# A change to a kernel

A Trainium2 kernel in Tile. Each change is traced through the code before it is run; then its result is given, and at the end why.

## The inputs

From the reference program:

~~~python
D_MODEL = 2048
BATCH = 1
SEQ = 256
DEPTH = 1
DEC_BATCH = 8
DEC_SEQ = 1
PAST_LEN = 2048
PAGE_SIZE = 128
N_META = 16
D_SSM = D_MODEL // 2
SSM_GROUP = 16
N_SSM_GROUPS = D_SSM // SSM_GROUP
SSM_STATE = 64
HEAD_DIM = 64
N_HEADS = (D_MODEL - D_SSM) // HEAD_DIM
N_KV_HEADS = 4
Q_PER_KV = N_HEADS // N_KV_HEADS
D_ATTN = N_HEADS * HEAD_DIM
D_KV = N_KV_HEADS * HEAD_DIM
D_IN = D_SSM + D_ATTN + 2 * D_KV
WINDOW = 128
BLOCK = 128
ROPE_THETA = 10000.0
D_FF = 5632
CONV_W = 3
EPS = 1e-6
NEG = -1e30
kernel_name = "hymba_s5_swa_convffn_step"
_first_inputs = setup_inputs
_narrow_inputs = setup_inputs
~~~

The reference program's inputs, by name, type and shape:

~~~text
x_prompt: float32 [1, 256, 2048]
x_sample: float32 [8, 1, 2048]
cache_k: float32 [1, 8, 128, 4, 64]
cache_v: float32 [1, 8, 128, 4, 64]
state_ssm_re: float32 [1, 8, 64, 64]
state_ssm_im: float32 [1, 8, 64, 64]
state_conv: float32 [1, 8, 2, 11264]
meta_tokens: float32 [16, 2048]
norm_mix_g: float32 [1, 2048]
w_in: float32 [1, 2048, 2560]
q_norm_g: float32 [1, 64]
k_norm_g: float32 [1, 64]
attn_sinks: float32 [1, 16]
lam_re: float32 [1, 64, 64]
lam_im: float32 [1, 64, 64]
log_dt: float32 [1, 64]
ssm_b_re: float32 [1, 64, 64, 16]
ssm_b_im: float32 [1, 64, 64, 16]
ssm_c_re: float32 [1, 64, 16, 64]
ssm_c_im: float32 [1, 64, 16, 64]
ssm_d: float32 [1, 64, 16]
w_glu: float32 [1, 1024, 1024]
b_glu: float32 [1, 1024]
ssm_out_g: float32 [1, 1024]
attn_out_g: float32 [1, 1024]
w_out: float32 [1, 2048, 2048]
norm_ffn_g: float32 [1, 2048]
w_up: float32 [1, 2048, 11264]
conv_w: float32 [1, 3, 11264]
conv_b: float32 [1, 11264]
w_down: float32 [1, 5632, 2048]
~~~

## The kernel

This version passes the check below. Parts that the changes do not touch are left out, as marked.

~~~python
import math
from contextlib import ExitStack, nullcontext
import numpy as np
import concourse.bass as bass
import concourse.tile as tile
from concourse import mybir
from concourse.masks import make_identity
F32 = mybir.dt.float32
FR = mybir.dt.float32r
BF = mybir.dt.bfloat16
I32 = mybir.dt.int32
AF = mybir.ActivationFunctionType
OP = mybir.AluOpType
AX = mybir.AxisListType
PSUM = bass.MemoryType.PSUM
D = 2048
DFF = 5632
NPT = 272
NS = 8
T = NPT + NS
C0 = 14
NR = T - C0
NY = NR - 2
CH = 4
NCH = NPT // CH
UC = NS + NCH + NS
SC_ = NCH + NS
PAST = 2048
EPS = 1e-6
NEG = -1e30
MAGIC = 12582912.0
TWO_PI = 6.283185
# ... lines 33 to 35 left out
def rope_tables():
    half = 32
    inv = (10000.0 ** (-np.arange(half) * 2.0 / 64)).astype(np.float32)
    pos = np.concatenate([np.arange(NPT), np.full(NS, PAST)]).astype(np.float32)
    ang = (pos[:, None] * inv[None, :]).astype(np.float32).astype(np.float64)
    c = np.cos(ang).T.astype(np.float32)
    s = np.sin(ang).T.astype(np.float32)
    return (np.ascontiguousarray(np.concatenate([c, c, c, c], 0)),
            np.ascontiguousarray(np.concatenate([-s, s, -s, s], 0)))
VLEN = {"vec0": dict(norm_mix_g=16, norm_ffn_g=16, ssm_out_g=8, attn_out_g=8, b_glu=8, qk=4, sinks=16, sinkcol=1),
# ... lines 46 to 48 left out
VOFF = {}
# ... lines 50 to 54 left out
def body(ctx, tc, I, O, dbg=None):
    nc = tc.nc
    dbg = dbg or {}
    V, A, G, PE = nc.vector, nc.scalar, nc.gpsimd, nc.tensor
    def tt(o, a, b, op, eng=V):
        return eng.tensor_tensor(o, a, b, op=op)
    def add(o, a, b, eng=V):
        return tt(o, a, b, OP.add, eng)
    def sub(o, a, b, eng=V):
        return tt(o, a, b, OP.subtract, eng)
    def mul(o, a, b, eng=V):
        return tt(o, a, b, OP.mult, eng)
    const = ctx.enter_context(tc.tile_pool(name="const", bufs=1))
    keep = ctx.enter_context(tc.tile_pool(name="keep", bufs=1))
    wpool = ctx.enter_context(tc.tile_pool(name="wpool", bufs=3))
    small = ctx.enter_context(tc.tile_pool(name="small", bufs=2))
    dram = ctx.enter_context(tc.tile_pool(name="dram", bufs=1, space=bass.MemoryType.DRAM))
    order = ctx.enter_context(ExitStack())
    order.enter_context(tc.manual_schedule(engines={PE.engine}))
    def pool(st, name, side="left", bufs=1, **kw):
        if "space" not in kw:
            kw["side"] = side
        return st.enter_context(tc.tile_pool(name=name, bufs=bufs, reuse_waits="tile", **kw))
    vt = {}
    def vload(p, a, eng, tag=None):
        vt[a] = p.tile([128, sum(VLEN[a].values())], F32, name=a, tag=tag or a)
        eng.dma_start(vt[a], I[a])
    def vsl(name):
        a, o, n = VOFF[name]
        return vt[a][:, o:o + n]
    def vcol(name, i=0):
        return vsl(name)[:, i:i + 1]
# ... lines 87 to 89 left out
    Vc0 = ap.tile([128, 4, 256], F32, name="Vc0")
# ... lines 91 to 96 left out
    xT = stp.tile([128, 16, T], F32, name="xT")
    xs = stp.tile([128, 8, T], F32, name="xs")
    ident = const.tile([128, 128], F32)
    make_identity(nc, ident)
    ones = const.tile([128, 128], F32)
    V.memset(ones, 1.0)
    cvec = const.tile([128, 2], F32)
# ... lines 104 to 106 left out
    identb = ap.tile([128, 128], BF, name="identb")
    G.tensor_copy(identb, ident)
    mf = stp.tile([128, 256], F32, name="mf")
    maskb = {}
    for nm in ("A", "B"):
        G.memset(mf, 0.0)
        lo, hi = (0, 16) if nm == "A" else (0, 128)
        keys2 = slice(hi, hi + 128)
        lag = 16 if nm == "A" else 128
        G.affine_select(out=mf[:, lo:hi], in_=mf[:, lo:hi], pattern=[[1, hi]], compare_op=OP.is_ge, fill=NEG,
# ... lines 117 to 119 left out
        mb = ap.tile([128, 256], BF, name=f"mask{nm}")
        G.tensor_copy(mb, mf)
        maskb[nm] = mb
    maskM = ap.tile([2, 16, 16], F32, name="maskM")
# ... lines 124 to 126 left out
    xh = xgp.tile([128, 16, T], FR)
    xl = xgp.tile([128, 16, T], FR)
    rsb = xgp.tile([128, T], F32)
# ... lines 130 to 134 left out
    def rsqrt(dst, v, n, w):
        t = small.tile([128, 64], F32, name="rq_t")[:n, :w]
        d = dst
        V.tensor_scalar(d.bitcast(I32), v.bitcast(I32), -0.5, 1597463007.0, op0=OP.mult, op1=OP.add)
        for _ in range(3):
            mul(t, v, d)
            V.scalar_tensor_tensor(t, t, -0.5, d, op0=OP.mult, op1=OP.mult)
            r = V.scalar_tensor_tensor(d, t, 1.5, d, op0=OP.add, op1=OP.mult)
        return r.ins
    gate = [None]
    gate_a = [None]
    def row_rstd(sqs, n, width, dst, ps):
        ch = (0, 128, n - 128)
        vs = small.tile([128, 3], F32, name="rs_v")
# ... lines 149 to 151 left out
        rs = small.tile([128, 3], F32, name="rs_r")
        dg = small.tile([128, 3, 128], F32, name="dg", bufs=1)
        with tc.high_priority():
            V.tensor_scalar(vs, ps[:, 500:503], 1.0 / width, EPS, op0=OP.mult, op1=OP.add)
            rsqrt(rs, vs, 128, 3)
            gate[0] = mul(dg, ident[:, None, :].to_broadcast([128, 3, 128]), rs[:, :, None].to_broadcast([128, 3, 128])).ins
        yield
        PE.matmul(ps[:, 0:384], ones, dg.rearrange("p a b -> p (a b)"), start=True, stop=True)
        A.copy(dst[:, :256], ps[:, :256])
        A.copy(dst[:, 256:], ps[:, 640 - n:384])
        yield
    UD = ((1, 1, 0), (2, 1, 0), (1, 1, 0), (0, 2, 0), (0, 1, 1), (1, 1, 0), (0, 1, 0), (0, 0, 0))
    SD = ((1, 0), (1, 1), (1, 1), (1, 1), (1, 1), (1, 0), (0, 1), (1, 1))
    OA = ((1, 1, 1), (1, 0, 2), (2, 0, 1), (1, 0, 2), (1, 0, 1), (2, 0, 1), (1, 1, 1), (1, 1, 1))
    def wload(wv, k0, nk, c0, width):
        w = wpool.tile([128, 1024 // width, width], F32, name="w", tag="w", bufs=3)
        nc.sync.dma_start(w[:, :nk, :], wv[:, k0:k0 + nk, c0:c0 + width])
        return w
    def wsplit(w, nk, width):
        wh = wpool.tile([128, 1024 // width, width], FR, name="wh", tag="wh", bufs=2)
        wl = wpool.tile([128, 1024 // width, width], FR, name="wl", tag="wl", bufs=2)
        with tc.high_priority():
            A.copy(wh[:, :nk, :], w[:, :nk, :])
            sub(wl[:, :nk, :], w[:, :nk, :], wh[:, :nk, :].bitcast(F32))
        return wh, wl
    plan, raw, parts = [], [], []
    def wget(n):
        while len(raw) < min(n + 4, len(plan)):
            raw.append(wload(*plan[len(raw)]))
        while len(parts) < min(n + 2, len(plan)):
            b = len(parts)
            parts.append(wsplit(raw[b], plan[b][2], plan[b][4]))
            raw[b] = None
        return parts[n]
    def mm3(ps, wh, wl, xh, xl, st, sp):
        PE.matmul(ps, wh, xh, start=st, stop=False)
        PE.matmul(ps, wh, xl, start=False, stop=False)
        PE.matmul(ps, wl, xh, start=False, stop=sp)
    def project(wv, kts, c0, xh, xl, cols, evac, pool=None, width=128, tag="acc", step=8, hold=False):
        n = cols.stop - cols.start
        nm, nk = width // 128, 1024 // width
        base, K = len(plan), len(kts)
        nb = -(-K // nk)
        b0s = [b * nk for b in range(nb)] if K % nk == 0 else [b * nk for b in range(nb - 1)] + [K - (K - (nb - 2) * nk) // 2]
        ends = b0s[1:] + [K]
        for b0, b1 in zip(b0s, ends):
            plan.append((wv, kts[b0][0], b1 - b0, c0, width))
        def steps():
            ps = [(pool or acc).tile([128, 512], F32, name=f"acc{m}", tag=tag) for m in range(nm)]
            for b, (b0, b1) in enumerate(zip(b0s, ends)):
                ks = kts[b0:b1]
                wh, wl = wget(base + b)
                for m in range(nm):
                    for j, (_, xk) in enumerate(ks):
                        c = slice(m * 128, (m + 1) * 128)
                        mm3(ps[m][:, :n], wh[:, j, c], wl[:, j, c], xh[:, xk, cols], xl[:, xk, cols],
                            b0 + j == 0, b0 + j == len(kts) - 1)
                        last = b0 + j == len(kts) - 1 and m == nm - 1
                        if (j + 1) % step == 0 and not last:
                            yield
            if hold:
                yield
            for m in range(nm):
                r = evac(m, ps[m][:, :n])
                if r is not None:
                    yield from r
            yield
        return steps()
    def run(g):
        for _ in g:
            pass
    def chain(*gs):
        for g in gs:
            yield from g
    def stream(units, prev=None):
        for g in units:
            if prev:
                next(prev)
            next(g)
            if prev:
                run(prev)
            yield
            next(g)
            yield
            prev = g
        run(prev)
        yield
    def slices(g, n=1):
        for _ in range(n):
            with tc.issue_after(gate[0]) if gate[0] else nullcontext():
                with tc.issue_after(gate_a[0]) if gate_a[0] else nullcontext():
                    next(g, None)
    buf = keep.tile([128, 16, NR], F32, name="buf")
# ... lines 245 to 250 left out
    vx = keep.tile([128, 256], F32, name="vx")
    vM, vS, kS = vx[0:16], vx[32:40], vx[64:72]
    vA = keep.tile([128, 256], F32, name="vA")
    vB = keep.tile([128, 256], F32, name="vB")
    rq = keep.tile([128, 49], F32, name="rq")
    nrq = keep.tile([128, 49], F32, name="nrq")
    nsk = keep.tile([128, 16], F32, name="nsk")
    V.tensor_scalar(nsk, vsl("sinks"), -1.0, None, op0=OP.mult)
    sel = keep.tile([128, 35], F32, name="sel")
# ... lines 260 to 263 left out
    P = pp.tile([128, 40, 32], F32, name="P")
# ... lines 265 to 267 left out
        def new():
            nxt[0] += 1
            return P[:, nxt[0] - 1, :]
        def rnd(o, a, scale=None):
            if scale is None:
                V.tensor_scalar(o, a, MAGIC, MAGIC, op0=OP.add, op1=OP.subtract)
            else:
                V.tensor_scalar(o, a, scale, MAGIC, op0=OP.mult, op1=OP.add)
                V.tensor_scalar(o, o, MAGIC, None, op0=OP.subtract)
# ... lines 277 to 311 left out
    def prm_tables():
        t0 = pp.tile([128, 32, 16], F32, name="t0")
        t1 = pp.tile([128, 32, 5], F32, name="t1")
# ... lines 315 to 322 left out
        io = pp.tile([128, 16], F32, name="io")
        G.iota(io, pattern=[[1, 16]], base=0, channel_multiplier=0, allow_small_or_imprecise_dtypes=True)
        tmp = pp.tile([128, 32, 16], F32, name="tmp")
        yield
# ... lines 327 to 337 left out
        for h in range(0, 32, 8):
            r8 = slice(h, h + 8)
            sn8, cs8 = snT[:, r8], csT[:, r8]
            add(sn8.rearrange("p r (a b) -> p r a b", b=16), t1[:, r8, :, None].to_broadcast([128, 8, 5, 16]),
# ... lines 342 to 376 left out
    def prm_trig():
        for h in range(0, 32, 8):
            r8 = slice(h, h + 8)
            sn8, cs8 = snT[:, r8], csT[:, r8]
            A.activation(cs8, sn8, AF.Abs)
            A.activation(cs8, cs8, AF.Sin, scale=-TWO_PI, bias=cvec[:, 1:2])
            A.activation(sn8, sn8, AF.Sin, scale=TWO_PI)
            yield
    def prm_maps():
        w1 = pq.tile([128, 8, 4, 16], F32, name="w1")
        w2 = pq.tile([128, 8, 4, 16], F32, name="w2")
# ... lines 388 to 395 left out
        for h in range(0, 32, 8):
            r_ = slice(h, h + 8)
            Br, Bi = BB[:, r_, 0, 3, :], BB[:, r_, 1, 3, :]
            c, d = (crci[:, k, r_, None].to_broadcast([128, 8, 16]) for k in range(2))
# ... lines 400 to 426 left out
        for h in range(0, 32, 8):
            r_ = slice(h, h + 8)
            pr, pi = (PW[:, k, r_, None, :].to_broadcast([128, 8, 16, 4]) for k in range(2))
            Rb, Nb = (z[:, r_, :, None].to_broadcast([128, 8, 16, 4]) for z in (R0, N0))
# ... lines 431 to 442 left out
    def b8(x):
        return x[:, :, None].to_broadcast([128, 32, 8])
    sq = stp.tile([128, 4, T], F32, name="sq")
    sq2 = pp.tile([128, 2, T], F32, name="sq2")
    w_in = I["w_in"].rearrange("(k p) n -> p k n", p=128)
    kts16 = [(k, k) for k in range(16)]
    kvb = [big.tile([128, 2, 512], F32, name=f"kvb{m}", tag="big") for m in range(2)]
    kv_ps = [kvb[m // 2][:, m % 2, :T] for m in range(4)]
    NF = 6
    chunks = ((0, 2), (2, 2), (4, 4), (8, 4), (12, 4))
    kw = {}
    def kv_loads(to):
        for b in range(2 * len(kw), min(to, 16), 2):
            for k, m in chunks:
                if k == b:
                    nc.sync.dma_start(xT[:, k:k + m, :], I["x_t"][:, k:k + m, :])
            kw[b] = wload(w_in, b, 2, 2048, 512)
            if b == 0:
                vload(pp, "vec1", nc.scalar)
    def x_sums(k, m):
        if k == 0:
            A.activation(sq2, xT[:, 0:m, :], AF.Square)
        else:
            A.activation(sq[:, :m], xT[:, k:k + m, :], AF.Square)
            for j in range(0, m, 2):
                add(sq2, sq2, sq[:, j:j + 2])
    prm = prm_small()
    def x_parts(k, m):
        ch = slice(k, k + m)
        A.copy(xh[:, ch, :], xs[:, ch, :])
        sub(xl[:, ch, :], xs[:, ch, :], xh[:, ch, :].bitcast(F32))
    for k, m in chunks:
# ... lines 475 to 483 left out
        for b in range(k, k + m, 2):
            kv_loads(b + 6)
            wp = wsplit(kw[b], 2, 512) if k >= NF else None
            for j in range(2):
                for f in range(4):
                    cc = slice(f * 128, (f + 1) * 128)
                    if k < NF:
                        PE.matmul(kv_ps[f], kw[b][:, j, cc], xs[:, b + j, :], start=b + j == 0, stop=False)
# ... lines 492 to 500 left out
    rs1 = row_rstd([sq2[:, 0], sq2[:, 1]], T, D, rsb, one.tile([128, 512], F32, name="rps", tag="one"))
    qg = pool(qg_ctx, "qg")
    vload(qg, "vec3", nc.sync)
    vload(const, "vec2", nc.sync)
    nc.sync.dma_start(Vc0, I["cache_v"][0:4].rearrange("b k d -> k b d"))
    st_ctx.close()
    ssm_ctx = ExitStack()
    sp = pool(ssm_ctx, "ssm", "right")
    SO = sp.tile([128, 2, 9, 32], F32, name="SO")
    csT = sp.tile([128, 32, 80], F32, name="csT")
    snT = sp.tile([128, 32, 80], F32, name="snT")
    PW = sp.tile([128, 2, 32, 4], F32, name="PW")
    crci = sp.tile([128, 2, 32], F32, name="crci")
    mg4 = sp.tile([128, 32], F32, name="mg4")
    ah0 = sp.tile([128, 2, 32, 8], F32, name="ah0")
    mask = sp.tile([128, SC_], F32, name="mask")
    sdp = sp.tile([128, 8], F32, name="sdp")
# ... lines 518 to 521 left out
    h0T = vsl("h0").rearrange("p (i r b) -> p i r b", i=2, b=8)
    run(prm)
    prm = prm_tables()
    kvr = qg.tile([128, 4, T], F32, name="kvr")
    uus = [xgp.tile([128, CH, UC], F32, name=f"uu{i}", bufs=1) for i in range(1)]
# ... lines 527 to 529 left out
    ud = dram.tile([8, CH, 16, 8, UC], F32, name="ud")
    yd = dram.tile([8, 128, 2, 2, SC_], F32, name="yd")
    def u_evac(i):
        def ev(_, ps):
            uu = uus[0]
            mul(uu[:, :, NS:NS + NCH].rearrange("p j c -> p c j"), ps[:, :NPT].rearrange("p (c j) -> p c j", j=CH),
                rsb[:, :NPT].rearrange("p (c j) -> p c j", j=CH))
            mul(uu[:, 0, 0:NS], ps[:, NPT:T], rsb[:, NPT:T])
            G.tensor_copy(uu[:, CH - 1, NS + NCH:UC], uu[:, 0, 0:NS])
            for j in range(CH):
                nc.sync.dma_start(ud[i, j].rearrange("h r c -> r h c"), uu[:, j, :])
        return ev
    qk = qg.tile([128, 4, T], F32, name="qk")
    def rot(ps, n):
        s = small.tile([128, T], F32, name="rope_s", tag="ta")[:, :n]
        for q in range(4):
            gate_a[0] = A.copy(s[32 * q:32 * q + 32, :], ps[32 * (q ^ 1):32 * (q ^ 1) + 32, :]).ins
        return s
    def squares(ps):
        n = ps.shape[1]
        s = small.tile([128, T], F32, name="sqr_s", tag="tb")[:, :n]
        A.activation(s, ps, AF.Square)
        return s
    def new_values(t, c, n=4):
        for b in range(n):
            nc.gpsimd.dma_start(t[0:1, b, :], vS[c + b:c + b + 1, :])
    def kv_chain():
        for i, (tab, g) in enumerate((("cos", 0), ("sin", 1), ("cos", 2), ("sin", 3))):
            V.scalar_tensor_tensor(qk[:, i, :], vsl(tab), vcol("qk", g), rsb, op0=OP.mult, op1=OP.mult)
        kss = one.tile([128, 512], F32, name="kss", tag="one")
        vts = []
        for m in range(2):
# ... lines 562 to 569 left out
            v = qg.tile([128, T], F32, name=f"v_t{m}")
            mul(v, kvr[:, 2 + m, :], rsb)
            vts.append(v)
        ks4 = qg.tile([4, T], F32, name="ks4")
# ... lines 574 to 576 left out
        ktp = one.tile([128, 512], F32, name="ktp", tag="one")
        kv_ = small.tile([128, 3, 4], F32, name="kv_")
# ... lines 579 to 583 left out
        kr = small.tile([128, 3, 4], F32, name="kr")
# ... lines 585 to 587 left out
        for m in range(2):
            for i, (c, n) in enumerate(kch):
                kb = kbs[m, i] = qg.tile([128, 2, 64], F32, name=f"kb{m}{i}")
                G.tensor_copy(kb[:n], kr[:n, i, 2 * m:2 * m + 2, None].to_broadcast([n, 2, 64]))
        for m in range(2):
            vp = one.tile([128, 4, 128], F32, name="vp", tag="one")
# ... lines 594 to 598 left out
        nc.sync.dma_start(O["vp"], vB)
        nc.sync.dma_start(O["vs"][:, 127, :], vS)
        new_values(Vc0, 0)
        for m in range(2):
            kbp = one.tile([128, 512], F32, name="kbp", tag="one")
            for i, (c, n) in enumerate(kch):
                PE.matmul(kbp[:, c:c + n], kbs[m, i][:n].rearrange("p a b -> p (a b)"), ident[:n, :n], start=True, stop=True)
            yield
            mul(kT[:, m, :], kT[:, m, :], kbp[:, :T])
# ... lines 608 to 612 left out
        ksp = one.tile([128, 512], F32, name="ksp", tag="one")
# ... lines 614 to 616 left out
        A.copy(kS, ksp[:8, :256])
        nc.sync.dma_start(O["ks"][:, 127, :], kS)
        yield
    qss = msc.tile([128, 512], F32, name="qss", tag="msc")
    qsq, qro = {}, {}
    def q_evac(f):
        def ev(_, ps):
            s = squares(ps)
            r = rot(ps, NR)
            mul(qT[:, f, :], ps, qk[:, 0, C0:T])
            yield
            mul(r, r, qk[:, 1, C0:T])
            add(qT[:, f, :], qT[:, f, :], r)
            PE.matmul(qss[:16, :NR], sel[:, 15 - 2 * f:31 - 2 * f], s, start=f == 0, stop=f == 7)
        return ev
    w_out = I["w_out"].rearrange("(k p) n -> p k n", p=128)
    w_glu = I["w_glu"].rearrange("(k p) n -> p k n", p=128)
    k8 = [(k, k) for k in range(8)]
    ah = ap.tile([128, 8, NR], FR, name="ah")
    al = ap.tile([128, 8, NR], FR, name="al")
    osq = ap.tile([128, NR], F32, name="osq")
    def oa_evac(f):
        def ev(_, ps):
            s = small.tile([128, T], F32, name="oas", tag="ta")[:, :NR]
            mul(s, ps, ors)
            add(x2[:, f, :], x2[:, f, :], s)
        return ev
    qs_ = stream([project(w_in, kts16, 1024 + f * 128, xh, xl, slice(C0, T), q_evac(f), hold=True) for f in range(8)])
    us = stream([project(w_in, kts16, i * 128, xh, xl, slice(0, T), u_evac(i), hold=True) for i in range(8)])
    wget(-1)
    for f in range(4):
        A.copy(kvr[:, f, :], kv_ps[f])
    kvc = kv_chain()
    for i in range(16):
# ... lines 651 to 655 left out
        if i >= 2:
            slices(prm, 1)
    run(kvc)
    run(prm)
    run(qs_)
    run(prm)
    QC = (("A", 2, 128), ("B", 130, 128), ("M", 0, 2))
    def q_norm():
        q16 = qg.tile([16, NR], F32, name="q16")
        mul(q16, qss[:16, :NR], rsb[:16, C0:T])
        mul(q16, q16, rsb[:16, C0:T])
        qd = qg.tile([16, 8, 16], F32, name="qd")
        mul(qd, q16[:, NR - 8:NR, None].to_broadcast([16, 8, 16]), ident[:16, None, :16].to_broadcast([16, 8, 16]))
        yield
        qtp = msc.tile([128, 512], F32, name="qtp", tag="msc")
        qv = small.tile([128, 49], F32, name="qv")
        for i, (_, c, n) in enumerate(QC):
            PE.transpose(qtp[:, 16 * i:16 * i + 16], q16[:, c:c + 128], ident[:16, :16])
        PE.matmul(qtp[:, 48:49], qd.rearrange("p a b -> p (a b)"), ones[:16, 0:1], start=True, stop=True)
        with tc.high_priority():
            V.tensor_scalar(qv, qtp[:, 0:49], 1.0 / 64, EPS, op0=OP.mult, op1=OP.add)
# ... lines 677 to 682 left out
    next(us)
    run(qn)
    qg_ctx.close()
    pp_ctx.close()
    sp2 = pool(ssm_ctx, "ssm2", "right")
    BB = sp2.tile([128, 32, 2, CH, 16], F32, name="BB")
    CZ = sp2.tile([128, 32, 2, 16], F32, name="CZ")
    CC = sp2.tile([128, 32, 2, 16, CH], F32, name="CC")
# ... lines 691 to 696 left out
    Qb = sm.tile([128, 8, 2, 2, 4], F32, name="Qb")
# ... lines 698 to 703 left out
    def att_out(f, src, c, n):
        m = src.shape[1]
        for a in range(m):
            g = vcol("attn_out_g", f + a)
            A.activation(ah[:, f + a, c:c + n], src[:, a], AF.Copy, scale=g)
            V.scalar_tensor_tensor(al[:, f + a, c:c + n], src[:, a], g, ah[:, f + a, c:c + n].bitcast(F32),
                                   op0=OP.mult, op1=OP.subtract)
        z = small.tile([128, T], F32, name="osqt", tag="tb")[:, :m * n].rearrange("p (a b) -> p a b", a=m)
# ... lines 712 to 717 left out
    def att_out_all(o, c, n):
        g = sm.tile([128, 8, n], F32, name=f"gs{n}")
        mul(g, o, vsl("attn_out_g")[:, :, None].to_broadcast([128, 8, n]))
        A.copy(ah[:, :, c:c + n], g)
        sub(al[:, :, c:c + n], g, ah[:, :, c:c + n].bitcast(F32))
        q = sm.tile([128, 8, n], F32, name=f"gq{n}")
        mul(q, o, o)
        V.tensor_reduce(osq[:, c:c + n], q.rearrange("p f b -> p b f"), axis=AX.X, op=OP.add)
    def att_group(nm, kv):
# ... lines 727 to 730 left out
        sps = big.tile([128, 2, 2, 256], F32, name="sps", tag="big")
        for b in range(2):
            PE.matmul(sps[:, b, :, :nk], identb, maskb[nm][:, None, :nk].to_broadcast([128, 2, nk]), start=True, stop=False)
        for r in range(4):
            h = 4 * kv + r
            p = slice(64 * (h % 2), 64 * (h % 2) + 64)
            PE.matmul(sps[:, r % 2, r // 2, :nk], qT[p, h // 2, q0:q0 + 128], kd[p, kv, k0:k0 + nk], start=False, stop=r >= 2)
        st = aw.tile([128, 8, 4], F32, name="st")
# ... lines 739 to 749 left out
        P = aw.tile([128, 4, 256], F32, name="P", bufs=1)
# ... lines 751 to 762 left out
        ppt = big.tile([128, 2, 4, 128], F32, name="ppt", tag="big")
# ... lines 764 to 766 left out
        for bi, (c, n, vv) in enumerate(blocks):
            pt = aw.tile([128, 4, 128], F32, name="pt")
# ... lines 769 to 771 left out
        ops = msc.tile([128, 2, 128], F32, name="ops", tag="msc")
# ... lines 773 to 778 left out
    def att_sample():
        ssp = one.tile([128, 8, 2, 8], F32, name="ssp", tag="one")
        def pair(name):
            return sm.tile([128, 512], F32, name=name, tag="kv", bufs=3)
        Vc1 = []
        for c in (0, 4):
            KTs = []
            for b in (c, c + 2):
                KT = pair("KT").rearrange("p (t b k) -> p t b k", t=2, b=2)
# ... lines 788 to 791 left out
            for b in range(4):
                for t in range(2):
                    PE.matmul(ssp[:, c + b, t, :], KTs[b // 2][:, t, b % 2, :], Qb[:, c + b, t].rearrange("p a b -> p (a b)"),
                              start=True, stop=True)
        for b in (4, 6):
            Vc1.append(pair("Vc1").rearrange("p (b d) -> p b d", b=2))
            nc.gpsimd.dma_start(Vc1[-1], I["cache_v"][b:b + 2].rearrange("b k d -> k b d"))
        sT = sm.tile([128, 128], F32, name="sT")
        A.copy(sT, ssp.rearrange("p a b c -> p (a b c)"))
# ... lines 801 to 803 left out
        s2 = one.tile([128, 128], F32, name="s2", tag="one")
        PE.transpose(s2, sT, ident)
        sst = sm.tile([128, 8], F32, name="sst")
# ... lines 807 to 812 left out
        Ps = sm.tile([128, 128], F32, name="Ps")
# ... lines 814 to 820 left out
        p2 = one.tile([128, 128], F32, name="p2", tag="one")
        PE.transpose(p2, Ps, ident)
        PTs = sm.tile([128, 8, 2, 8], F32, name="PTs")
        A.copy(PTs.rearrange("p a t b -> p (a t b)"), p2)
        yield
        osp = one.tile([128, 2, 8, 8], F32, name="osp", tag="one")
        for c in (0, 4):
            if c:
                yield
            for b in range(4):
                for t in range(2):
                    PE.matmul(osp[:, t, c + b, :], (Vc1[b // 2][:, b % 2] if c else Vc0[:, b])[:, 128 * t:128 * t + 128], PTs[:, c + b, t], start=True, stop=True)
        oS = sm.tile([128, 8, 8], F32, name="oS")
        for s_ in range(2):
            for par in range(2):
                A.copy(oS[64 * par:64 * par + 64].rearrange("p (t s a) b -> p t s a b", t=2, s=2)[:, :, s_],
                       osp[64 * s_:64 * s_ + 64, :, :, 4 * s_ + par:4 * s_ + 4:2].rearrange("p t b a -> p t a b"))
        yield
        att_out_all(oS, NR - 8, 8)
        yield
    def att_meta():
        mps = [p.tile([2, 8, 16], F32, name="mps", tag=n) for p, n in ((one, "one"), (msc, "msc"))]
        for h in range(16):
            p = slice(64 * (h % 2), 64 * (h % 2) + 64)
            PE.matmul(mps[h % 2][:, h // 2, :], qT[p, h // 2, 0:2], kd[p, h // 4, 0:16], start=True, stop=True)
        mS = small.tile([128, T], F32, name="mS", tag="ta")[:2, :256].rearrange("p (h k) -> p h k", k=16)
        mst = aw.tile([2, 4, 16], F32, name="mst", bufs=1)
        def b16(x):
            return x[:, :, None].to_broadcast([2, 16, 16])
        rm = rq[:2, 32:48].rearrange("p (a b) -> p a b", b=2)
        for b in range(2):
            mul(mS.rearrange("p (a b) k -> p a b k", b=2)[:, :, b], mps[b], rm[:, :, b, None].to_broadcast([2, 8, 16]))
        add(mS, mS, maskM)
        mm, ms, md, mr = (mst[:, i, :] for i in range(4))
        V.tensor_reduce(mm, mS, axis=AX.X, op=OP.max)
        tt(mm, mm, sinks[:2, :], OP.max)
        sub(mS, mS, b16(mm))
        A.activation(mS, mS, AF.Exp)
        sub(ms, sinks[:2, :], mm)
        A.activation(ms, ms, AF.Exp)
        yield
        V.tensor_reduce(md, mS, axis=AX.X, op=OP.add)
        add(md, md, ms)
        V.reciprocal(mr, md)
        mul(mS, mS, b16(mr))
        yield
        mtp = one.tile([16, 16, 2], F32, name="mtp", tag="one")
        for h in range(16):
            PE.transpose(mtp[:, h, :], mS[:, h, :], ident[:2, :2])
        mT = aw.tile([16, 16, 2], F32, name="mT", bufs=1)
        A.copy(mT, mtp)
        yield
        mop = one.tile([128, 8, 2], F32, name="mop", tag="one")
        for kv in range(4):
            for par in range(2):
                PE.matmul(mop[64 * par:64 * par + 64, 2 * kv:2 * kv + 2, :], vM[:, 64 * kv:64 * kv + 64],
                          mT[:, 4 * kv + par:4 * kv + 4:2, :], start=True, stop=True)
        oM = sm.tile([128, 8, 2], F32, name="oM")
        A.copy(oM, mop)
        att_out_all(oM, 0, 2)
        yield
    gs_ = [att_group(nm, kv) for nm in ("A", "B") for kv in range(4)]
    sg, mg = att_sample(), att_meta()
    def side(k):
        for _ in range(k):
            if next(mg, 1) == 1:
                next(sg, None)
    trig = prm_trig()
    slices(trig, 4)
    next(gs_[0])
    next(us)
    next(gs_[0])
    for i in range(1, 9):
        if i < 8:
            next(gs_[i])
        for _ in range(UD[i - 1][0]):
            next(us)
        side(SD[i - 1][0])
        next(gs_[i - 1])
        if i < 8:
            next(gs_[i])
        slices(prm, 1)
        for _ in range(UD[i - 1][1]):
            next(us)
        next(gs_[i - 1])
        slices(prm, 3)
        for _ in range(UD[i - 1][2]):
            next(us)
        side(SD[i - 1][1])
    run(us)
    for g in (mg, sg, prm, trig):
        run(g)
    tc.keep_in_program_order(nc.gpsimd.dma_start(O["ks"][:, 0:127, :], I["cache_k"][:, 1:, :]))
    tc.keep_in_program_order(nc.gpsimd.dma_start(O["vs"][:, 0:127, :], I["cache_v"][:, 1:, :]))
    aw_ctx.close()
    pq_ctx.close()
    xg_pool.close()
    sw = pool(ssm_ctx, "ssmw", "right", bufs=2)
    C0s = [sw.tile([128, 4, 2, 2, 16], F32, name=f"C0b{i}", bufs=1) for i in range(2)]
    kzs = [sw.tile([128, 2 * CH - 1, 16], F32, name=f"kz{i}", bufs=1) for i in range(2)]
    eye = small.tile([128, 16], F32, name="eye", tag="rq_t")
    eyed = sw.tile([128, 8, 16], F32, name="eyed", bufs=1)
    V.tensor_reduce(eye, ident.rearrange("p (b h) -> p h b", h=16), axis=AX.X, op=OP.add)
    mul(eyed, eye[:, None, :].to_broadcast([128, 8, 16]), sdp[:, :, None].to_broadcast([128, 8, 16]))
    for t in (*C0s, *kzs):
        G.memset(t, 0.0)
    SO4 = SO.rearrange("p c b r -> p c r b")
    Li, U2, FIR, lpk = {}, {}, {}, {}
    d0 = sw.tile([128, 32, SC_], F32, name="d0", bufs=1)
    mul(d0, mg4[:, :, None].to_broadcast([128, 32, SC_]), mask[:, None, :].to_broadcast([128, 32, SC_]))
    S = [sw.tile([128, 2, 4, SC_ + NS + 1], F32, name=f"S{i}", bufs=1) for i in range(2)]
    for t in S:
        G.memset(t[:, :, :, NS:NS + 1], 0.0)
    def ssm_load(i):
        r4 = slice(4 * i, 4 * i + 4)
        U2[i] = sw.tile([128, 8, UC], F32, name="U2", bufs=3)
        for x in range(2):
            nc.sync.dma_start(U2[i][64 * x:64 * x + 64], ud[i].rearrange("j h r c -> (j h) r c"))
        for g in range(2):
            q = slice(64 * g, 64 * g + 64)
            A.copy(C0s[i % 2][q, :, :, g, :], CZ[q, r4])
    def bmap(i, r):
        return BB[:, 4 * i + r].rearrange("p c j h -> p (c j h)")
    def ssm_in(i):
        Li[i] = sw.tile([128, 4, 128], F32, name="Li")
        lpk[i] = big.tile([128, 2, 4, 128], F32, name="lps", tag="big")
        lps = lpk[i][:, 0]
        for r in range(4):
            PE.transpose(lps[:, r, :], bmap(i, r), ident)
        ktp = lpk[i][:, 1, 0, 0:64].rearrange("p (j h) -> p j h", h=16)
        for c in range(2):
            for r in range(4):
                PE.matmul(ktp[32 * r:32 * r + 32].rearrange("p j h -> p (j h)"), C0s[i % 2][:, r, c].rearrange("p g h -> p (g h)"),
                          bmap(i, r)[:, 64 * c:64 * c + 64], start=c == 0, stop=c == 1)
        A.copy(Li[i], lps)
        kz = kzs[i % 2]
        A.copy(kz[:, 0:CH - 1], ktp[:, 0:CH - 1])
        add(kz[:, CH - 1], ktp[:, CH - 1], eyed[:, i])
    def ssm_fir(i):
        kz = kzs[i % 2]
        fps = lpk[i][:, 1]
        for j in range(CH):
            PE.transpose(fps[0:64, j, :], kz[:, CH - 1 - j:2 * CH - 1 - j, :].rearrange("p j h -> p (j h)"), ident)
        FIR[i] = sw.tile([128, 4, 16, CH], F32, name="FIR")
        for g in range(2):
            A.copy(FIR[i][64 * g:64 * g + 64].rearrange("p r h j -> p j r h"),
                   fps[0:64].rearrange("p j (r g h) -> p j r g h", g=2, h=16)[:, :, :, g])
    def ssm_state(i):
        r4 = slice(4 * i, 4 * i + 4)
        cs, sn = csT[:, r4, :SC_], snT[:, r4, :SC_]
        s = S[i % 2]
        A.copy(s[:, :, :, 0:NS], h0T[:, :, r4, :])
        vps = big.tile([128, 2, 4, 128], F32, name="vps", tag="big")
        for r in range(4):
            for g in range(2):
                for c in range(2):
                    x, y = slice(64 * c, 64 * c + 64), slice(64 * g, 64 * g + 64)
                    PE.matmul(vps[y, c, r, :SC_], Li[i][x, r, y], U2[i][x, 2 * r + g, NS:UC], start=True, stop=True)
        z = sw.tile([128, 2, 4, SC_], F32, name="z", bufs=1)
        q = sw.tile([128, 2, 4, SC_], F32, name="q", bufs=1)
        def both(x):
            return x[:, None].to_broadcast([128, 2, 4, SC_])
        mul(z, vps[:, :, :, :SC_], both(cs))
        mul(q, vps[:, ::-1, :, :SC_], both(sn))
        yield
        add(z[:, 0], z[:, 0], q[:, 0])
        sub(z[:, 1], z[:, 1], q[:, 1])
        for c in range(2):
            zz = z[:, c].rearrange("p a b -> p (a b)")
            V.tensor_tensor_scan(zz, d0[:, r4].rearrange("p a b -> p (a b)"), zz, 0.0, op0=OP.mult, op1=OP.add)
        yield
        sr, si = s[:, 0, :, NS + 1:], s[:, 1, :, NS + 1:]
        mul(s[:, :, :, NS + 1:], z, cs[:, None].to_broadcast([128, 2, 4, SC_]))
        mul(q, z[:, ::-1], sn[:, None].to_broadcast([128, 2, 4, SC_]))
        yield
        sub(sr, sr, q[:, 0])
        add(si, si, q[:, 1])
        G.tensor_copy(SO[:, :, 0, r4], s[:, :, :, NS + NCH])
        add(SO4[:, :, r4, 1:9], s[:, :, :, NS + NCH + 1:], ah0[:, :, r4, :], eng=G)
        yield
    def ssm_out(i):
        yps = [p.tile([128, 2, 256], F32, name="yps", tag=n) for p, n in ((one, "one"), (msc, "msc"))]
        for h in range(2):
            for part in range(3):
                for o in range(2):
                    for g in range(2):
                        r, x, y = 2 * h + o, slice(64 * g, 64 * g + 64), slice(64 * o, 64 * o + 64)
                        if part < 2:
                            lhs, rhs = CC[x, 4 * i + r, part], S[i % 2][x, part, r, 0:SC_]
                        else:
                            lhs, rhs = FIR[i][x, r], U2[i][x, 2 * r + g, 0:SC_]
                        PE.matmul(yps[g][y, h, :SC_], lhs.rearrange("p h j -> p (h j)"), rhs, start=part == 0, stop=part == 2)
        ysb = sw.tile([128, 2, 2, SC_], F32, name="ysb")
        for g in range(2):
            A.copy(ysb[:, g], yps[g][:, :, :SC_])
        nc.sync.dma_start(yd[i], ysb)
    gy_ctx = ExitStack()
    gy = pool(gy_ctx, "gy")
    yT = gy.tile([128, 8, NR], F32, name="yT")
    ors = gy.tile([128, NR], F32, name="ors")
    ors_ = row_rstd([osq], NR, 1024, ors, msc.tile([128, 512], F32, name="orps", tag="msc"))
    def gelu(i):
        yr = gy.tile([128, CH, SC_], F32, name="yr", bufs=2)
        for k in range(4):
            nc.sync.dma_start(yr[32 * k:32 * k + 32], yd[i, :, k // 2, k % 2, :].rearrange("(q j) c -> q j c", j=CH))
        yield
        A.activation(yT[:, i, 0:2], yr[:, 2:4, NS + 3], AF.Gelu_apprx_tanh)
        A.activation(yT[:, i, NR - 8:NR], yr[:, 0, 0:NS], AF.Gelu_apprx_tanh)
        A.activation(yT[:, i, 2:NR - 8].rearrange("p (c j) -> p c j", j=CH),
                     yr[:, :, NS + 4:].rearrange("p j c -> p c j"), AF.Gelu_apprx_tanh)
        yield
    gels = [gelu(i) for i in range(8)]
    oa = stream([project(w_out, [(8 + k, k) for k in range(8)], f * 128, ah, al, slice(0, NR),
                         oa_evac(f), step=4, hold=True) for f in range(16)])
    ssm_load(0)
    next(oa)
    next(ors_)
    ssm_in(0)
    ssm_load(1)
    for h in range(4):
        nc.sync.dma_start(x2[:, 4 * h:4 * h + 4], I["x_t"][:, 4 * h:4 * h + 4, C0:T])
    next(oa)
    next(ors_)
    ssm_fir(0)
    st_ = ssm_state(0)
    next(st_)
    ssm_in(1)
    next(oa)
    run(st_)
    ssm_fir(1)
    for i in range(8):
        st_ = ssm_state(i + 1) if i < 7 else iter(())
        next(st_, None)
        for _ in range(OA[i][0]):
            next(oa)
        next(st_, None)
        ssm_out(i)
        if i < 6:
            ssm_load(i + 2)
        next(st_, None)
        for _ in range(OA[i][1]):
            next(oa)
        if i < 6:
            ssm_in(i + 2)
        run(st_)
        for _ in range(OA[i][2]):
            next(oa)
        if i >= 2:
            next(gels[i - 2])
            next(gels[i - 2])
        if i < 6:
            ssm_fir(i + 2)
    next(gels[6])
    next(gels[6])
    next(gels[7])
    nc.sync.dma_start(O["states"], SO)
    ssm_ctx.close()
    x2p = pool(ctx, "x2", "right")
    x2h = x2p.tile([128, 16, NR], FR, name="x2h")
    x2l = x2p.tile([128, 16, NR], FR, name="x2l")
    xq = x2p.tile([128, NR], F32, name="xq")
    xr = x2p.tile([128, NR], F32, name="xr")
    glu_ctx = ExitStack()
    gl = pool(glu_ctx, "glu", "right")
    yh = gl.tile([128, 8, NR], FR, name="yh")
    yl = gl.tile([128, 8, NR], FR, name="yl")
    zh = gl.tile([128, 8, NR], FR, name="zh")
    zl = gl.tile([128, 8, NR], FR, name="zl")
    zq = gl.tile([128, NR], F32, name="zq")
    z7 = gl.tile([128, NR], F32, name="z7")
    zr = gl.tile([128, NR], F32, name="zr")
    half = gl.tile([128, 16], F32, name="half")
    V.tensor_scalar(half[:, 0:8], vsl("b_glu"), 0.5, None, op0=OP.mult)
    V.tensor_scalar(half[:, 8:16], vsl("ssm_out_g"), 0.5, None, op0=OP.mult)
    def g_evac(f):
        def ev(_, ps):
            s = small.tile([128, T], F32, name="sg", tag="ta")[:, :NR]
            A.activation(s, ps, AF.Tanh, scale=0.5, bias=half[:, f:f + 1])
            V.scalar_tensor_tensor(s, s, 1.0, yT[:, f, :], op0=OP.add, op1=OP.mult)
            yield
            g = half[:, 8 + f:9 + f]
            A.activation(zh[:, f, :], s, AF.Copy, scale=g)
            z = zq if f == 0 else z7 if f == 7 else small.tile([128, T], F32, name="zz", tag="tb")[:, :NR]
            A.activation(z, s, AF.Square)
            V.scalar_tensor_tensor(zl[:, f, :], s, g, zh[:, f, :].bitcast(F32), op0=OP.mult, op1=OP.subtract)
            if 0 < f < 7:
                add(zq, zq, z, eng=G)
        return ev
    def o_evac(f):
        def ev(_, ps):
            s = small.tile([128, T], F32, name="os", tag="ta")[:, :NR]
# ... lines 1112 to 1117 left out
            z = small.tile([128, T], F32, name="xz", tag="tb")[:, :NR]
# ... lines 1119 to 1122 left out
        return ev
    gs_ = stream([project(w_glu, k8, f * 128, yh, yl, slice(0, NR), g_evac(f), step=4, hold=True) for f in range(8)])
    os_ = [project(w_out, k8, f * 128, zh, zl, slice(0, NR), o_evac(f), step=4, hold=True,
                   **(dict(pool=big, tag="big") if f == 2 else {})) for f in range(16)]
    def parts_y(i):
        A.copy(yh[:, i], yT[:, i])
        sub(yl[:, i], yT[:, i], yh[:, i].bitcast(F32))
    for i in range(7):
        parts_y(i)
        next(oa, None)
    next(gels[7])
    parts_y(7)
    run(oa)
    run(gs_)
    next(os_[0])
    next(os_[1])
    zr_ = row_rstd([zq, z7], NR, 4096, zr, msc.tile([128, 512], F32, name="zps", tag="msc"))
# ... lines 1140 to 1143 left out
    next(zr_)
    run(os_[0])
    next(os_[2])
    run(os_[1])
    run(stream(os_[3:], os_[2]))
    gy_ctx.close()
    att_ctx.close()
    glu_ctx.close()
    ps_ctx.close()
    order.close()
    ffn_ctx = ExitStack()
    facc = pool(ffn_ctx, "facc", bufs=8, space=PSUM)
    fq = pool(ffn_ctx, "ffn2")
    fw = pool(ffn_ctx, "ffnw", bufs=2)
    xT = x2
    cin = fq.tile([128, 88, 20], F32, name="cin")
    nc.scalar.dma_start(cin, I["conv_in"])
    tc.keep_in_program_order(nc.gpsimd.dma_start(O["sc"], I["state_conv"][:, 1, :]))
    spre = fq.tile([128, 88, 8], F32, name="spre")
    stmp = fw.tile([128, 88, 8], F32, name="stmp", bufs=1)
    old = cin[:, :, 4:20].rearrange("p n (b j) -> p n b j", j=2)
    bc8 = [cin[:, :, j:j + 1].to_broadcast([128, 88, 8]) for j in range(4)]
    mul(spre, old[:, :, :, 0], bc8[0], eng=G)
    add(spre, spre, bc8[3], eng=G)
    mul(stmp, old[:, :, :, 1], bc8[1], eng=G)
    add(spre, spre, stmp, eng=G)
    coll = fq.tile([128, 88, 10], F32, name="coll")
    w_up = I["w_up"].rearrange("(k p) n -> p k n", p=128)
    w_down = I["w_down"].rearrange("(k p) n -> p k n", p=128)
    NH = 22
    hh = fq.tile([128, NH, NY], FR, name="hh")
    hl = fq.tile([128, NH, NY], FR, name="hl")
    def conv(n, ps, name):
        up = fw.tile([128, NR], F32, name="up")
        mul(up, ps, xr)
        G.tensor_copy(coll[:, n, :], up[:, NR - 10:NR])
        c = fw.tile([128, NY], F32, name=name, bufs=4)
        t = fw.tile([128, 256], F32, name="ct")
        A.activation(t, up[:, 2:258], AF.Identity, scale=cin[:, n, 2:3], bias=cin[:, n, 3:4])
        V.scalar_tensor_tensor(t, up[:, 1:257], cin[:, n, 1:2], t, op0=OP.mult, op1=OP.add)
        V.scalar_tensor_tensor(c[:, :256], up[:, 0:256], cin[:, n, 0:1], t, op0=OP.mult, op1=OP.add)
        V.scalar_tensor_tensor(c[:, 256:NY], up[:, 258:NR], cin[:, n, 2:3], spre[:, n, :], op0=OP.mult, op1=OP.add)
        return c
    for half in range(2):
        for mp in range(NH // 2):
            vals = {}
            def val_evac(m, ps):
                vals[m] = conv(half * NH + 2 * mp + m, ps, "cv")
            def gate_evac(m, ps):
                i = 2 * mp + m
                c = conv(44 + half * NH + i, ps, "cg")
                A.activation(c, c, AF.Silu)
                mul(c, c, vals[m])
                A.copy(hh[:, i, :], c)
                sub(hl[:, i, :], c, hh[:, i, :].bitcast(F32))
            base = (half * NH + 2 * mp) * 128
            g = project(w_up, kts16, base, x2h, x2l, slice(0, NR), val_evac, pool=facc, width=256, step=4)
            if half == 0 and mp == 0:
                next(g)
                xr_ = row_rstd([xq], NR, D, xr, facc.tile([128, 512], F32, name="xps", tag="acc"))
                for _ in range(2):
                    next(g)
                    with tc.high_priority():
                        next(xr_)
                    next(g)
            run(g)
            run(project(w_up, kts16, DFF + base, x2h, x2l, slice(0, NR), gate_evac, pool=facc, width=256))
        for mp in range(8):
            def d_evac(m, ps):
                f = 2 * mp + m
                x2 = xT[:, f, 2:]
                add(x2, x2, ps)
                if half == 1 and m == 1:
                    nc.scalar.dma_start(O["y"][:, f - 1:f + 1, :], xT[:, f - 1:f + 1, 2:])
            run(project(w_down, [(half * NH + i, i) for i in range(NH)], mp * 256, hh, hl, slice(0, NY), d_evac, pool=facc, width=256))
    nc.scalar.dma_start(O["conv"], coll)
    ffn_ctx.close()
_OUTS = {"y": (128, 16, NY), "kp": (128, 2, 128), "vp": (128, 256), "ks": (8, 128, 256), "vs": (8, 128, 256),
         "states": (128, 2, 9, 32), "conv": (128, 88, 10), "sc": (8, 11264)}
def prepare(I):
    I = {k: np.asarray(v) for k, v in I.items()}
    x = np.concatenate([I["meta_tokens"], I["x_prompt"][0], I["x_sample"][:, 0]])
    a = {}
    a["x_t"] = np.ascontiguousarray(x.T.reshape(16, 128, T).transpose(1, 0, 2))
    def col(v):
        return v.reshape(-1, 128).T
    def gp(v):
        v = v.reshape((32, 128) + v.shape[2:])
        return np.moveaxis(v, 0, 1).reshape(128, -1)
    cp = np.arange(1024).reshape(8, 2, 2, 2, 16).transpose(0, 3, 1, 2, 4).reshape(-1)
    qg, kg = I["q_norm_g"][0], I["k_norm_g"][0]
    swap = np.concatenate([np.arange(32, 64), np.arange(32)])
    cos, sin = rope_tables()
    h0 = [gp(np.moveaxis(I[n][0], 0, 2)) for n in ("state_ssm_re", "state_ssm_im")]
    v = dict(norm_mix_g=col(I["norm_mix_g"]), norm_ffn_g=col(I["norm_ffn_g"]), ssm_out_g=col(I["ssm_out_g"][0][cp]),
             attn_out_g=col(I["attn_out_g"]), b_glu=col(I["b_glu"][0][cp]),
             qk=np.stack([np.tile(g, 2) for g in (qg, qg[swap], kg, kg[swap])], 1),
             cos=cos, sin=sin, lam_re=gp(I["lam_re"][0]), lam_im=gp(I["lam_im"][0]),
             log_dt=gp(np.repeat(I["log_dt"][0][:, None], 64, 1)),
             b_re=gp(I["ssm_b_re"][0]), b_im=gp(I["ssm_b_im"][0]),
             c_re=gp(I["ssm_c_re"][0].transpose(0, 2, 1)), c_im=gp(I["ssm_c_im"][0].transpose(0, 2, 1)),
             h0=np.concatenate(h0, 1), ssm_d=I["ssm_d"][0].reshape(8, 128).T,
             sinks=np.tile(I["attn_sinks"], (128, 1)), sinkcol=np.tile(I["attn_sinks"][0], 8)[:, None])
    for n, d in VLEN.items():
        assert all(v[k].shape == (128, w) for k, w in d.items())
        a[n] = np.ascontiguousarray(np.concatenate([v[k] for k in d], 1))
    cw = np.concatenate([I["conv_w"][0], I["conv_b"], I["state_conv"][0].reshape(16, -1)])
    a["conv_in"] = np.ascontiguousarray(cw.reshape(20, 88, 128).transpose(2, 1, 0))
    ck = I["cache_k"][0].reshape(8, 128, 2, 128)
    a["ck_t"] = np.ascontiguousarray(ck.transpose(3, 2, 0, 1))
    a["cache_k"] = I["cache_k"][0].reshape(8, 128, 256)
    a["cache_v"] = I["cache_v"][0].reshape(8, 128, 256)
    a["state_conv"] = I["state_conv"][0]
    for n in ("w_in", "w_up", "w_down"):
        a[n] = I[n][0]
    a["w_glu"] = np.ascontiguousarray(I["w_glu"][0][cp][:, cp])
    a["w_out"] = np.concatenate([I["w_out"][0][cp], I["w_out"][0][1024:]])
    return a
def finish(r):
    y = r["y"].transpose(2, 1, 0).reshape(NY, D)
    st = r["states"].transpose(1, 2, 3, 0).reshape(2, 9, 64, 64)
    cv = r["conv"].transpose(2, 1, 0).reshape(10, 11264)
    kp = r["kp"].transpose(2, 1, 0).reshape(1, 1, 128, 4, 64)
    sc = np.stack([r["sc"], cv[2:]], 1)[None]
    out = (y[None, :256], y[256:, None], kp, r["vp"].reshape(1, 1, 128, 4, 64), st[0][None, :1], st[1][None, :1],
           cv[None, None, :2], r["ks"].reshape(1, 8, 128, 4, 64), r["vs"].reshape(1, 8, 128, 4, 64),
           st[0][None, 1:], st[1][None, 1:], sc)
    return tuple(np.ascontiguousarray(o) for o in out)
def kernel(**inputs):
    import concourse.bacc as bacc
    from concourse.bass_utils import run_bass_kernel_spmd
    arrays = prepare(inputs)
    nc = bacc.Bacc("TRN2", target_bir_lowering=False, num_devices=1)
    I = {n: nc.dram_tensor(n, a.shape, F32, kind="ExternalInput").ap() for n, a in arrays.items()}
    O = {n: nc.dram_tensor("out_" + n, s, F32, kind="ExternalOutput").ap() for n, s in _OUTS.items()}
    with tile.TileContext(nc, schedule_with_timeline_sim=True) as tc, ExitStack() as ctx:
        body(ctx, tc, I, O)
    r = run_bass_kernel_spmd(nc, [arrays], core_ids=[0])
    return finish({n: r.results[0]["out_" + n] for n in _OUTS})
~~~

## The check

Each version is built for the chip and then run in the instruction-level simulator with its race detector on. The run must end, and the outputs must be finite and agree with the reference within bounds. A version can fail by a data race, a semaphore race, a deadlock, NaN or inf, wrong values, a read of memory that it has not written, or a refusal by the build. The simulator fills memory that was never written with NaN and refuses most reads of bytes that still belong to an earlier tile. Tile gives a tile its slot at its first write; tiles of one tag take their slots in the order in which the code first writes them, while other ready work may be reordered; a deadlock over slots is found when the kernel is built.

## Change 1, to the kernel above

~~~diff
--- before.py
+++ after.py
@@ -885,6 +885,8 @@
         for _ in range(k):
             if next(mg, 1) == 1:
                 next(sg, None)
+    oas = [project(w_out, [(8 + k, k) for k in range(8)], f * 128, ah, al, slice(0, NR),
+                   oa_evac(f), step=4, hold=True) for f in range(16)]
     trig = prm_trig()
     slices(trig, 4)
     next(gs_[0])
@@ -902,6 +904,10 @@
         slices(prm, 1)
         for _ in range(UD[i - 1][1]):
             next(us)
+        if i == 8:
+            run(mg)
+            run(sg)
+            next(oas[0])
         next(gs_[i - 1])
         slices(prm, 3)
         for _ in range(UD[i - 1][2]):
@@ -910,8 +916,6 @@
     run(us)
     for g in (mg, sg, prm, trig):
         run(g)
-    tc.keep_in_program_order(nc.gpsimd.dma_start(O["ks"][:, 0:127, :], I["cache_k"][:, 1:, :]))
-    tc.keep_in_program_order(nc.gpsimd.dma_start(O["vs"][:, 0:127, :], I["cache_v"][:, 1:, :]))
     aw_ctx.close()
     pq_ctx.close()
     xg_pool.close()
@@ -1030,21 +1034,22 @@
                      yr[:, :, NS + 4:].rearrange("p j c -> p c j"), AF.Gelu_apprx_tanh)
         yield
     gels = [gelu(i) for i in range(8)]
-    oa = stream([project(w_out, [(8 + k, k) for k in range(8)], f * 128, ah, al, slice(0, NR),
-                         oa_evac(f), step=4, hold=True) for f in range(16)])
+    oa = stream(oas[2:], oas[1])
     ssm_load(0)
-    next(oa)
+    next(oas[0])
+    ssm_in(0)
+    next(oas[1])
     next(ors_)
-    ssm_in(0)
     ssm_load(1)
     for h in range(4):
         nc.sync.dma_start(x2[:, 4 * h:4 * h + 4], I["x_t"][:, 4 * h:4 * h + 4, C0:T])
-    next(oa)
-    next(ors_)
+    next(oas[1])
     ssm_fir(0)
     st_ = ssm_state(0)
     next(st_)
+    next(ors_)
     ssm_in(1)
+    run(oas[0])
     next(oa)
     run(st_)
     ssm_fir(1)
@@ -1208,6 +1213,9 @@
                     next(g)
             run(g)
             run(project(w_up, kts16, DFF + base, x2h, x2l, slice(0, NR), gate_evac, pool=facc, width=256))
+            if half == 0 and 1 <= mp <= 8:
+                for o, c in (("ks", "cache_k"), ("vs", "cache_v")):
+                    tc.keep_in_program_order(nc.gpsimd.dma_start(O[o][mp - 1, 0:127, :], I[c][mp - 1, 1:, :]))
         for mp in range(8):
             def d_evac(m, ps):
                 f = 2 * mp + m
~~~

### Trace

1. Hunks in order.
 - Before `trig`: the 16 `w_out` projections become a list `oas`, built ahead of the attention loop (`plan` entries only; no tile is made at that point).
 - In the loop at `i == 8`: `run(mg)`, `run(sg)`, `next(oas[0])` (PSUM tag "acc", weights "w"/"wh"/"wl", reads `ah`, `al`).
 - After the loop: two whole-cache `gpsimd` DMAs removed.
 - SSM prologue: `oa = stream(oas[2:], oas[1])`; the order of `oas[0]`, `oas[1]`, `ors_`, `ssm_in(0)` changes (tags "acc", "big", "msc").
 - FFN: eight pairs of DRAM-to-DRAM copies of `cache_k`/`cache_v` at `mp` 1..8 of half 0.

2. Plan order. `project` appends to `plan` when called. `qs_` and `us` are planned earlier; `gs_` and `os_` are created after the SSM part. With `oas` between, the order is still qs, us, oas, gs, os, and the `base` indices match consumption. Each `oas` unit has K=8, nk=1024//128=8, so one batch. The longer plan only lets `us` prefetch further.

3. How far `us` is at `i == 8`. A stream of 8 units yields 8*2+1=17 times. Printed `next(us)`: one before `run(qn)`, one after the first `next(gs_[0])`, and `UD` columns 0 to 2 total 2+2+2+2+2+2+1+0=13. That makes at least 15; left-out lines could add to it. At 15, unit u8 has issued its first 8 k-tiles and its second batch is still to come, in `run(us)`. So `oas[0]` can start ahead of the end of u8.

4. Does that break the weight slots? Call u8's batches e and e+1; `oas[0]` is e+2. `wget(e)` has already split e and e+1 into the two "wh" slots. `wget(e+2)` splits e+2 into e's slot, whose matmuls were issued earlier, and e+3 into e+1's slot, whose matmuls come later in the code. The e+3 `A.copy` therefore waits for the release of e+1, which depends on all of its accessors.
 Is there a cycle? The PE order is oas[0] k 0..3, the rest of `gs_[7]`, then u8's second half. `oas[0]` needs e+2 only, and u8's second half needs e+1, split long ago. Neither needs e+3. `manual_schedule` names only `PE.engine`, so the waiting ACT copy need not block other ready ACT work. When u8 reaches `wget(e+1)`, `parts[n]` still holds the old tile. No cycle, and no tile is overwritten.

5. Raw "w" slots, 3 of them. Loads e+4 and e+5 are issued: e+4 reuses e+1's slot (already split); e+5 reuses e+2's, which is freed by the split of e+2, and that split waits only for e's matmuls. Closed.

6. PSUM "acc". `next(os_[0])`, `next(os_[1])` keep two units open in `acc` while `os_[2]` is sent to `big`, so two slots exist. At `i == 8` u7 was finished by `run(prev)` at the 15th yield; u8 holds one slot and `oas[0]` takes the other. `run(us)` evacuates u8 before `next(oas[1])`. `oas[2]` starts inside the first `next(oa)`, after `run(oas[0])`. At most two are live.

7. Are the bytes of `ah`/`al` that `oas[0]` reads written? With `step=4` the first `next` covers xk 0..3, all NR=266 columns: meta 0..1, A 2..129, B 130..257, samples 258..265. `run(mg)` and `run(sg)` stand before it, and their `att_out_all` writes all 8 rows for the meta and sample columns. Groups write rows by `kv`: scores use `qT[p, h // 2]` with h=4kv+r, that is rows 2kv and 2kv+1. Rows 0..3 come from kv 0 and 1: `gs_[0]`, `gs_[1]`, `gs_[4]`, `gs_[5]`.
 Part of `att_group` is left out. Each group gets exactly four `next` calls and is never run to its end afterwards, so whatever it contributes is issued within four. `gs_[5]` receives its fourth at i=6. Only `gs_[7]` (kv 3, rows 6 and 7) is pending at the new call. The second `next(oas[0])`, k 4..7, is after the loop, when `gs_[7]` has had its fourth. Tile derives the read-after-write waits.

8. Does the early drain of `mg` and `sg` upset anything? They use "one" and "msc" tiles, each read out within their own steps: ssp, s2, p2, osp, and in `att_meta` mps, mtp, mop. The later `side(1)` finds `next(mg, 1) == 1` and then `next(sg, None)`, which is harmless, as is the later `run`. PE runs them in the order written, and printed inputs such as `Vc1` and `PTs` precede their reads. The left-out lines of `att_sample` are moved whole, in their own order.

9. Steps of `oas`. K=8 with hold yields three times: after k 3, at hold, after evacuation. `oas[0]`: loop; `next` to hold; `run` evacuates. `oas[1]`: `next`, `next` to hold; then `stream` begins with `next(prev)`, which evacuates it.
 `oa_evac` reads `ors` and `x2`. `ors` is bound before any evacuation and written by the second `next(ors_)`, placed just before `ssm_in(1)` and so before `run(oas[0])`. The `x2` loads from `I["x_t"]` also precede it. The first `next(ors_)` reads `osq` after all attention.

10. Could a plain `next(oa)` run out? The new stream yields 14*2+1=29 times. Unguarded calls: 1 plus the sum of `OA`, 3+3+3+3+2+3+3+3=23, giving 24. The seven later calls use `next(oa, None)`, so exhaustion after 5 of them is allowed, and `run(oa)` is a no-op then. All 16 outputs are evacuated before `gs_` runs.

11. "big" and "msc" order. "big" sees lps(0), vps(0), lps(1), as before, because `ssm_in(0)`, `ssm_fir(0)`, `next(st_)`, `ssm_in(1)` keep their sequence. The msc tile `orps` is finished by the second `next(ors_)`, ahead of `ssm_out(0)`, which next takes "msc". The moved matmuls use separate banks: the PSUM section of the Trainium skill gives a `first_mm` clear the bank of its own output only, so an open acc group keeps its bits while `ssm_in` starts others.

12. FFN copies. `NH // 2` is 11, so mp 1..8 all occur; rows mp-1 = 0..7 each once. Shapes are [127,256] on both sides: `O[o][mp - 1, 0:127, :]` and `I[c][mp - 1, 1:, :]`. Row 127 is written elsewhere, from `kS`/`vS`, so the bytes are disjoint. The inputs are read-only. New body names `o` and `c`: the printed nested functions that use them bind their own. These DMAs read or write no tile, so a program-order position on the gpsimd queue brings no wait into a cycle. The removed block took no data wait that a later instruction relied on.

13. Weighing. No fault was found. The riskiest access is `oas[0]` starting while u8's second weight batch is unread; it is closed by `return parts[n]` with slot release after all accessors, and by PE never needing e+3 before u8. Next is the early read of `ah`/`al`, closed by `run(mg)`, `run(sg)` and the four-step count. Left-out lines leave some residual doubt about PSUM slots. The forecast is a pass.

Verdict before the run: it passes the check (chance of passing: 84 in 100).

### Result

The version passed the check. It also gave the right result on a Trainium2 chip.

## Why change 1 passed

A near version read memory that it had not written, or went out of bounds:

~~~text
RuntimeError: Attempt to read data for sbuf tensor ah_454 (id: 63) accessed memory that's partially uninitialized
~~~

From that version to this one:

~~~diff
--- before.py
+++ after.py
@@ -906,4 +906,6 @@
             next(us)
         if i == 8:
+            run(mg)
+            run(sg)
             next(oas[0])
         next(gs_[i - 1])
~~~

The tightest place is the first `next(oas[0])` at `i == 8`. With `step=4` it issues matmuls that read rows 0 to 3 of `ah` and `al` over all 266 columns, meta and sample columns included. Rows 0 to 3 of blocks A and B belong to kv 0 and 1, whose groups have had their four `next` calls by `i == 6`. The meta and sample columns come from `att_out_all`, called at the end of `att_meta` and `att_sample`.

`run(sg)` places the sample write before the read; the meta write has already been issued by then, so `run(mg)` adds nothing. The near version differs only by lacking these two lines, and its message names `ah` as partially uninitialized.

Up to that point `side` makes 12 steps. `att_meta` takes four of them, and its `att_out_all` lies within the fourth, so columns 0 and 1 are written. Eight steps go to `att_sample`, so the missing columns are likely 258 to 265; the message gives no columns, and some of its yields may lie in left-out lines. A later `run(sg)` follows, too late for that read.

The rule, from the code and the message: Tile's dependencies follow the order in which the code issues accesses, so a read issued ahead of its writer gets no wait for it.

The trace in hindsight. The forecast was right; step 7 decided it. Step 3 is false: "2+2+2+2+2+2+1+0=13" should be 2+3+2+2+2+2+1+0=14, so at least 16 stream steps are done, and "its second batch is still to come" is wrong: u8 is at its hold or past it, with at most its evacuation left. Step 4's "whose matmuls come later in the code" is false: e+1's matmuls are already issued. So is its PE order ending "then u8's second half", and its "`wget(e+2)` splits e+2": `wget(e+1)` has already split e+2. Step 5's "loads e+4 and e+5 are issued" holds only in part for this call: `wget(e+1)` has loaded e+4, so only e+5 is new. Step 13's "second weight batch is unread" falls with them; that risk did not exist. Steps 7 and 8 rested partly on left-out lines of `att_group` and `att_sample`. The pass settles the doubt about PSUM slots.

To carry over. When a consumer is moved ahead of the end of interleaved generators, count each producer generator's steps up to the new place, and check that every column the first slice reads has been written by then or is drained by an explicit `run`.
